# A change to a kernel

A Trainium2 kernel in raw Bass. Each change is traced through the code before it is run; then its result is given, and at the end why.

## The inputs

From the reference program:

~~~python
D_MODEL = 1024
BATCH = 1
SEQ = 256
DEPTH = 2
DEC_BATCH = 8
DEC_SEQ = 1
PAST_LEN = 1024
PAGE_SIZE = 128
BRANCH_W = D_MODEL // 2
HEAD_DIM = 64
ROPE_THETA = 500000.0
EPS = 1e-6
NEG = -1e30
FORCE = 1e9
Q_BLOCK = 128
HG_HEADS = 4
HG_K = BRANCH_W // HG_HEADS
HG_V = BRANCH_W // HG_HEADS
HG_CHUNK = 64
DSA_HEADS = BRANCH_W // HEAD_DIM
DSA_KV_HEADS = 2
IDX_HEADS = 8
IDX_DIM = 64
DSA_TOPK = 256
NSA_HEADS = BRANCH_W // HEAD_DIM
NSA_KV_HEADS = 2
CMP_BLOCK = 32
CMP_STRIDE = 16
CMP_HIDDEN = HEAD_DIM
SEL_BLOCK = 64
SEL_TOPN = 16
WINDOW = 512
DSA_KV_W = DSA_KV_HEADS * HEAD_DIM
NSA_KV_W = NSA_KV_HEADS * HEAD_DIM
IN_SPLITS = (
    HG_HEADS * HG_K, HG_HEADS * HG_K, HG_HEADS * HG_V, BRANCH_W,
    DSA_HEADS * HEAD_DIM, DSA_KV_W, DSA_KV_W, IDX_HEADS * IDX_DIM, IDX_DIM, IDX_HEADS, BRANCH_W,
    NSA_HEADS * HEAD_DIM, NSA_KV_W, NSA_KV_W, NSA_KV_W, NSA_KV_W, NSA_KV_W, NSA_KV_W, NSA_HEADS * 3, BRANCH_W,
    D_MODEL, D_MODEL, D_MODEL,
)
def setup_inputs(seed: int = 0) -> dict:
    key = jax.random.key(seed)
    ks = jax.random.split(key, 20)
    nrm = lambda k, shape, scale: scale * jax.random.normal(k, shape, jnp.float32)
    n_pages = PAST_LEN // PAGE_SIZE
    n_used = DEC_BATCH * n_pages
    n_phys = n_used + (n_used + 3) // 4
    page_table = jax.random.permutation(ks[2], n_phys)[:n_used].reshape(DEC_BATCH, n_pages).astype(jnp.int32)
    wc = min(WINDOW, PAST_LEN)
    return {
        'x_prompt': nrm(ks[0], (BATCH, SEQ, D_MODEL), 1.0),
        'x_sample': nrm(ks[1], (DEC_BATCH, DEC_SEQ, D_MODEL), 1.0),
        'cache_kv': nrm(ks[3], (DEPTH, n_phys, PAGE_SIZE, CACHE_W), 1.0),
        'page_table': page_table,
        'state_win': nrm(ks[4], (DEPTH, DEC_BATCH, wc, WIN_W), 1.0),
        'state_hgrn': nrm(ks[5], (DEPTH, DEC_BATCH, HG_HEADS, HG_K, HG_V), 0.3),
        'norm_g': 1.0 + nrm(ks[6], (DEPTH, D_MODEL), 0.02),
        'w_in': nrm(ks[7], (DEPTH, D_MODEL, IN_COLS), D_MODEL ** -0.5),
        'hgrn_lb_logits': nrm(ks[8], (DEPTH, HG_HEADS * HG_K), 0.5),
        'hgrn_onorm_g': 1.0 + nrm(ks[9], (DEPTH, HG_HEADS * HG_V), 0.02),
        'dsa_qk_norm_g': 1.0 + nrm(ks[10], (DEPTH, 2, HEAD_DIM), 0.02),
        'dsa_idx_k_norm_g': 1.0 + nrm(ks[11], (DEPTH, IDX_DIM), 0.02),
        'nsa_qk_norm_g': 1.0 + nrm(ks[12], (DEPTH, 4, HEAD_DIM), 0.02),
        'nsa_cmp_pe': nrm(ks[13], (DEPTH, 2, CMP_BLOCK, HEAD_DIM), 0.1),
        'nsa_cmp_w1': nrm(ks[14], (DEPTH, 2, CMP_BLOCK * HEAD_DIM, CMP_HIDDEN), (CMP_BLOCK * HEAD_DIM) ** -0.5),
        'nsa_cmp_b1': nrm(ks[15], (DEPTH, 2, CMP_HIDDEN), 0.01),
        'nsa_cmp_w2': nrm(ks[16], (DEPTH, 2, CMP_HIDDEN, HEAD_DIM), CMP_HIDDEN ** -0.5),
        'w_branch': nrm(ks[17], (DEPTH, 3, BRANCH_W, D_MODEL), BRANCH_W ** -0.5),
        'w_out': nrm(ks[18], (DEPTH, D_MODEL, D_MODEL), D_MODEL ** -0.5),
    }
def setup_inputs(seed=0):
    import zlib
    import numpy as np
    out = dict(_drawn_inputs(seed))
    spreads = {}
    factors = {'hgrn_onorm_g': 5.776,
     'dsa_qk_norm_g': 7.088,
     'dsa_idx_k_norm_g': 6.094,
     'nsa_qk_norm_g': 4.405,
     'nsa_cmp_pe': 5.228,
     'nsa_cmp_b1': 43.758}
    for name, (base, spread) in spreads.items():
        noise = np.random.default_rng([zlib.crc32(name.encode()), seed]).standard_normal(out[name].shape)
        drawn = base * np.exp(spread * noise) if base else spread * noise
        out[name] = jnp.asarray(drawn.astype(out[name].dtype))
    for name, factor in factors.items():
        out[name] = (out[name] * factor).astype(out[name].dtype)
    return out
~~~

## The kernel

This version passes the check below. Parts that the changes do not touch are left out, as marked.

~~~python
import numpy as np
import concourse.bass as bass
from concourse import mybir
from contextlib import ExitStack
F32 = mybir.dt.float32
I32 = mybir.dt.int32
ALU = mybir.AluOpType
ACT = mybir.ActivationFunctionType
AXX = mybir.AxisListType.X
D = 1024
LP = 256
NS = 8
# ... lines 13 to 33 left out
NU = NS * 4
# ... lines 35 to 171 left out
def hybrid_step(nc, x_prompt, x_sample, cache_kv, page_table, state_win, state_hgrn, norm_g, w_in,
# ... lines 173 to 176 left out
    with ctx:
# ... lines 178 to 254 left out
        S = at(14112, NS, 4, 128)
# ... lines 256 to 315 left out
        ps = ctx.enter_context(nc.psum_tensor("ps", [128, 8, 512], F32))
# ... lines 317 to 374 left out
        spill_out, back_in = [sem(f"spill_out{a}") for a in range(2)], [sem(f"back_in{a}") for a in range(2)]
# ... lines 376 to 382 left out
        cp_p = Steps("cp_p", ["h 0", "h 1", "out 0", "out 1", "s", "t", "o"] + [f"gb {c}" for c in range(3)])
# ... lines 384 to 386 left out
        pg_p = Steps("pg_p", sum([[f"T {u}"] + [f"s {u // 4 - 1}"] * (u >= 4 and u % 4 == 1) for u in range(NU)], []) + [f"s {NS - 1}"])
        pg_a = Steps("pg_a", [f"C {u}" for u in range(NU)])
        pg_v = Steps("pg_v", sum([[f"C {u}", f"D {u}"] + [f"W {u // 4}"] * (u % 4 == 3) for u in range(NU)], []))
# ... lines 390 to 447 left out
            return kD[0][:, s % 2, :].rearrange("p (n d) -> p n d", n=NPG) if a == 0 else kD[1][s % 2]
        def blocks_of(s, k, u):
            return cT[halves[u], s % 2, :, :, :].rearrange("p v t (g n) -> p v g n t", g=2)[:, :, :, 16 * k:16 * k + 16, :]
        def pairs_of(bank, g, u):
            return ps[halves[g], bank, :].rearrange("p (v n t u) -> p v n t u", v=2, t=ST, u=2)[:, :, :, :, u]
        def key_and_selected(pg, c):
            return bass.AP(pg.tensor, pg[:, c:c + 128].offset, [pg.ap[0], [576, 2], [1, 128]], runtime_checks=pg.runtime_checks)
        def page_numbers(engine, odd):
            return {(s, i): engine.value_load(pt[0:1, s * NPG + i:s * NPG + i + 1], min_val=0, max_val=cache_kv.shape[1] - 1)
                    for s in range(NS) for i in range(odd, NPG, 2)}
        def page_rows(l, page):
            return cache_kv[bass.ds(l, 1), bass.ds(page, 1), :, :].rearrange("a b p c -> p (a b) c")[:, 0]
        def load_index_keys(engine, l, pair, pages):
            u = pair % 2
            engine.wait_ge(skey_p.sem, skey_p(l, f"T {pair - 2}") if pair >= 2 else skey_p.before(l, f"T {pair + 2}"))
            for i in range(NPG):
                for h in range(2):
                    if (2 * pair + h, i) in pages:
                        engine.dma_start(ikst[:, u, i, h * HD:h * HD + HD], page_rows(l, pages[2 * pair + h, i])[:, 256:320])\
                            .then_inc(ik_in[u][i % 2], 16)
        def load_keys(engine, l, s, odd, pages):
            for k in range(4):
                u = s * 4 + k
                pg = page_rows(l, pages[s, 2 * k + odd])
                if s:
                    engine.wait_ge(pg_p.sem, pg_p(l, f"T {u - 4}"))
                    engine.wait_ge(pg_v.sem, pg_v(l, f"D {u - 4}"))
                engine.dma_start(kst[:, u % 4, odd, 0:128], pg[:, 0:128]).then_inc(page_in[u % 4][odd], 16)
                engine.dma_start(kst[:, u % 4, odd, 128:512], pg[:, 320:704]).then_inc(page_in[u % 4][odd], 16)
        def load_values(engine, l, s, odd, pages):
            for k in range(4):
                pg = page_rows(l, pages[s, 2 * k + odd])
                engine.dma_start(V[:, s, 2 * k + odd, :, :], key_and_selected(pg, 128)).then_inc(v_in[odd], 16)
        def first_keys(engine, l, odd, pages):
# ... lines 482 to 490 stand in the diff
        @block.sync
        def _(sp):
            sp.dma_start(cst[:, 0:NFIRST], const[:, 0:NFIRST]).then_inc(first_in, 16)
            for t in range(2):
                sp.dma_start(xr[:, t, :], x_prompt[0, t * 128:t * 128 + 128]).then_inc(x_in, 16)
            sp.dma_start(xsr, x_sample.rearrange("s o d -> s (o d)")).then_inc(x_in, 16)
            def small_loads(l):
                l1 = bass.ds(l, 1)
                sp.dma_start(norm_row, norm_g[l1, :].rearrange("a (k p) -> (a k) p", k=KD)).then_inc(small_in, 16)
                sp.dma_start(gho[:, :], hgrn_onorm_g[l1, :].rearrange("a (h v) -> v (a h)", h=4)).then_inc(small_in, 16)
                sp.dma_start(gains_row[0:2, :], dsa_qk_norm_g[l1].rearrange("a g d -> (a g) d")).then_inc(small_in, 16)
                sp.dma_start(gains_row[2:3, :], dsa_idx_k_norm_g[l1]).then_inc(small_in, 16)
                sp.dma_start(gains_row[3:7, :], nsa_qk_norm_g[l1].rearrange("a g d -> (a g) d")).then_inc(small_in, 16)
                sp.dma_start(pe_row, nsa_cmp_pe[l1].rearrange("a k s d -> s (a k) d")).then_inc(small_in, 16)
                sp.dma_start(b1[0:HD, :], nsa_cmp_b1[l1].rearrange("a k d -> d (a k)")).then_inc(small_in, 16)
                for i, (kv, c) in enumerate(((0, 0), (0, HD), (1, 0))):
                    sp.dma_start(w2[:, i, c:c + HD], nsa_cmp_w2[l, kv]).then_inc(small_in, 16)
            sp.wait_ge(init_done, 2)
            small_loads(0)
            for l in range(DEPTH):
                l1 = bass.ds(l, 1)
                def send(name):
                    slot = SLOT_AT[name][0]
                    at_ = STREAM.index(name)
                    if l and at_ < NSLOT:
                        sp.wait_ge(ga_p.sem, ga_p(l - 1, LAST_USE[LAST_IN_SLOT[slot]]))
                    if at_ >= NSLOT:
                        old = STREAM[at_ - NSLOT]
                        if old in SLAB_OF:
                            sp.wait_ge(proj_ready, l * NJOB + LAST_JOB[old])
                        elif old == "qr":
                            sp.wait_ge(pg_p.sem, pg_p(l, f"s {NS - 1}"))
                        elif old[0] == "m":
                            sp.wait_ge(mx_p.sem, mx_p(l, LAST_USE[old]))
                        else:
                            sp.wait_ge(ga_p.sem, ga_p(l, LAST_USE[old]))
                    for dst, src in slab_sources(name, l):
                        sp.dma_start(dst, src).then_inc(slab_in[slot], 16)
                for name in FRONT:
                    if name in SLAB_OF:
                        send(name)
                    if l == 0 and name == "iq0":
                        sp.dma_start(cst[:, NFIRST:], const[:, NFIRST:]).then_inc(consts_in, 16)
                        for i in range(DEPTH):
                            sp.dma_start(lbl[:, i, :], hgrn_lb_logits[i].rearrange("(h k) -> k h", h=4)).then_inc(lb_in, 16)
                        sp.dma_start(pt[:, :], page_table.rearrange("(o a) b -> o (a b)", o=1)).then_inc(pages_in, 16)
                if l == 0:
                    sp.wait_ge(pages_in, 16)
                    pages = page_numbers(sp, 0)
                load_index_keys(sp, l, 0, pages)
                for name in BACK[:3]:
                    send(name)
                load_index_keys(sp, l, 1, pages)
                for name in BACK[3:]:
                    send(name)
                load_index_keys(sp, l, 2, pages)
                load_index_keys(sp, l, 3, pages)
                for name in GATES[:3]:
                    send(name)
                sp.wait_ge(sidx_p.sem, sidx_p(l, "flat"))
                for h in range(4):
                    sp.dma_start(S[:, :, h, :], state_hgrn[l1, :, h].rearrange("a s k v -> k (a s) v")).then_inc(S_in, 16)
                for name in GATES[3:] + STREAM[len(SLABS):len(SLABS) + 3]:
                    send(name)
                for kv in range(2):
                    for k in range(2):
                        sp.dma_start(w1[:, kv, :, k * HD:k * HD + HD],
                                     nsa_cmp_w1[l, kv].rearrange("(k t q) c -> k q t c", k=2, t=ST)[k]).then_inc(w1_in, 16)
                for name in ("m03", "m10"):
                    send(name)
                sp.wait_ge(hg_out, l * 16 + 16)
                sp.wait_ge(hs_out, l * 16 + 16)
                for q in range(4):
                    sp.dma_start(gsel[32 * q:32 * q + 24], gate_rows.rearrange("r (n c) -> r n c", n=12)).then_inc(gsel_in, 16)
                for name in ("m11", "m12"):
                    send(name)
# ... lines 567 to 573 stand in the diff
                    if s:
                        load_keys(sp, l, s, 0, pages)
                    if s == 2:
                        sp.wait_ge(spill_out[0], l * 16 + 16)
                    sw = state_win[l1, bass.ds(s, 1), :, :].rearrange("a b (t p) c -> p (a b t) c", t=4)
# ... lines 579 to 590 stand in the diff
                    sp.wait_ge(dx_p.sem, dx_p(l, "x 0"))
                    sp.dma_start(sig[a], spill[a]).then_inc(back_in[a], 16)
                for name in STREAM[STREAM.index("b10"):]:
                    send(name)
                if l + 1 < DEPTH:
                    small_loads(l + 1)
            for t in range(2):
                sp.wait_ge(y_a.sem, y_a(0, f"y {t}"))
                sp.wait_ge(y_v.sem, y_v(0, f"y {t}"))
                for i in range(2):
                    sp.dma_start(y_prompt[0, i * 128:i * 128 + 128, t * 512:t * 512 + 512], xr[:, i, t * 512:t * 512 + 512]).then_inc(y_out, 16)
            sp.wait_ge(y_v.sem, y_v(0, "ys"))
            sp.dma_start(y_sample.rearrange("s o d -> s (o d)"), xsr).then_inc(y_out, 16)
            sp.wait_ge(y_out, 80)
        @block.gpsimd
        def _(pool):
            nc.gpsimd.memset(w2[:, :, :], 0.0)
            nc.gpsimd.memset(QF[:, :, :], 0.0)
            nc.gpsimd.memset(small_row[:, :], 0.0)
            nc.gpsimd.memset(QC[:, :, :], 0.0)
            nc.gpsimd.memset(HVs, 0.0)
            pool.drain().then_inc(init_done, 1)
            pool.wait_ge(pages_in, 16)
            pages = page_numbers(pool, 1)
            for l in range(DEPTH):
                l1 = bass.ds(l, 1)
                one = lambda ap: ap.rearrange("a t c -> (a t) c")
                pool.wait_ge(x_ready, l + 1)
                load_index_keys(pool, l, 0, pages)
                load_index_keys(pool, l, 1, pages)
                load_index_keys(pool, l, 2, pages)
                load_index_keys(pool, l, 3, pages)
                pool.wait_ge(rows_a.sem, rows_a(l, "rows"))
                for t in range(2):
                    pool.dma_start(one(p_rows[l1, 0, t * 128:t * 128 + 128, :]), row[:, t, :]).then_inc(rows_out, 16)
                    pool.dma_start(one(p_win[l1, 0, t * 128:t * 128 + 128, :]), wrow[:, t, :]).then_inc(rows_out, 16)
                pool.dma_start(one(s_rows[l1, :, 0, :]), row[0:NS, 2, :]).then_inc(rows_out, 16)
                pool.dma_start(one(s_win[l1, :, WIN - 1, :]), wrow[0:NS, 2, :]).then_inc(rows_out, 16)
                pool.dma_start(s_win[l1, :, 0:WIN - 1, :].rearrange("a s w c -> (a s) w c"),
                               state_win[l1, :, 1:WIN, :].rearrange("a s w c -> (a s) w c")).then_inc(win_out, 16)
                pool.wait_ge(hg_a.sem, hg_a(l, "sfin"))
                pool.dma_start(p_hgrn[l1, 0].rearrange("a h k v -> k (a h) v"), cb[:, :, 0:128]).then_inc(hg_out, 16)
                pool.wait_ge(hg_v.sem, hg_v(l, "sn 1"))
                pool.dma_start(s_hgrn[l1].rearrange("a s h k v -> k (a s) h v"), S[:, :, :, :]).then_inc(hs_out, 16)
                for u, h2 in enumerate(halves):
                    for kv, z in enumerate((Z_NCK, Z_NCV)):
                        for g, h in enumerate(halves):
                            nc.gpsimd.tensor_copy(XP[h2, kv, :, g * NPB:(g + 1) * NPB],
                                                  Z[h, z, 0:LP].rearrange("p (n t u) -> p t n u", t=ST, u=2)[:, :, :, u])
                        nc.gpsimd.tensor_copy(XP[h2, kv, :, 2 * NPB:], peT[h2, kv, :].rearrange("p (k t u) -> p t k u", t=ST, u=2)[:, :, :, u])
# ... lines 641 to 648 stand in the diff
                        for r in range(4):
                            for c in range(4):
                                nc.gpsimd.tensor_copy(QR[quarter[r], c].rearrange("p a (s x) -> p a s x", s=NS)[:, :, :, 0:NH],
                                                      QF[quarter[c], 1:3, :].rearrange("p a (s h) -> p a s h", s=NS))
                        pool.drain().then_inc(qr_in, 1)
                    pool.wait_ge(mx_a.sem, mx_a(l, f"m {8 * a + 7}"))
                    if l:
                        pool.wait_ge(back_in[a], l * 16)
                    pool.dma_start(spill[a], raw[a]).then_inc(spill_out[a], 16)
                    if a == 0:
                        first_keys(pool, l, 1, pages)
                        window_values(pool, l, 0)
                pool.wait_ge(cp_v.sem, cp_v(l, "prompt done"))
                pool.wait_ge(rows_out, l * 96 + 96)
                for s in range(NS):
                    if s:
# ... lines 665 to 673 stand in the diff
                    window_values(pool, l, s)
            pool.wait_ge(rows_out, DEPTH * 96)
            pool.wait_ge(win_out, DEPTH * 16)
            pool.wait_ge(hg_out, DEPTH * 16)
            pool.wait_ge(hs_out, DEPTH * 16)
        def is_T(job):
            return job[0] not in "VS"
        @block.tensor
        def _(pe):
            mm = nc.tensor.matmul
            def keep_busy(bank, n):
                for _ in range(n):
                    mm(ps[:, bank, 0:LT], idle[:, 0:128], idle, start=True, stop=True)
            pe.wait_ge(idle_set, 1)
            keep_busy(5, 9)
            pe.wait_ge(first_in, 16)
            pe.wait_ge(init_done, 2)
            def small_transposes(l):
                pe.wait_ge(small_in, l * 160 + 160)
                nc.tensor.transpose(ps[:, 7, 0:71], small_row[0:71, :], ident[0:71, 0:71]).then_inc(norm_p.sem, norm_p.mark("small"))
            def sum_squares(l, k):
                pe.wait_ge(norm_a.sem, norm_a(l, f"sq {k}"))
                last = mm(ps[:, 6, 0:LT], ones, SQX[:, k, :], start=(k == 0), stop=(k == KD - 1))
                if k == KD - 1:
                    last.then_inc(norm_p.sem, norm_p.mark("sum"))
            pe.wait_ge(x_in, 48)
            for k in range(KD):
                c = slice(k * 128, k * 128 + 128)
                for t in range(2):
                    nc.tensor.transpose(ps[:, k, t * 128:t * 128 + 128], xr[:, t, c], ident)
                nc.tensor.transpose(ps[:, k, LP:LT], xsr[:, c], ident[0:NS, 0:NS]).then_inc(nx_p.sem, nx_p.mark(f"xT {k}"))
            pe.wait_ge(nx_v.sem, nx_v(0, f"x {KD - 1}"))
            small_transposes(0)
            for k in range(KD):
                sum_squares(0, k)
            pe.sem_inc(skey_p.sem, skey_p.n)
            for l in range(DEPTH):
# ... lines 711 to 996 left out
                for kv in range(2):
                    for t in range(ST):
                        last = mm(ps[:, kv, 0:2 * NPB + 2], w1[:, kv, t, :], XP[:, kv, t, :], start=(t == 0), stop=(t == ST - 1))
                    last.then_inc(cp_p.sem, cp_p.mark(f"h {kv}"))
# ... lines 1001 to 1005 left out
                last.then_inc(cp_p.sem, cp_p.mark("out 0"))
# ... lines 1007 to 1009 left out
                last.then_inc(cp_p.sem, cp_p.mark("out 1"))
# ... lines 1011 to 1016 left out
                last.then_inc(cp_p.sem, cp_p.mark("s"))
# ... lines 1018 to 1025 left out
                last.then_inc(cp_p.sem, cp_p.mark("t"))
# ... lines 1027 to 1033 left out
                last.then_inc(cp_p.sem, cp_p.mark("o"))
                pe.wait_ge(gsel_in, l * 64 + 64)
                pe.wait_ge(cp_v.sem, cp_v(l, "nb"))
                for c in range(3):
# ... lines 1038 to 1042 left out
                    last.then_inc(cp_p.sem, cp_p.mark(f"gb {c}"))
# ... lines 1044 to 1048 left out
                def page_scores(s):
                    pe.wait_ge(pg_v.sem, pg_v(l, f"W {s}"))
# ... lines 1051 to 1053 left out
                                out = ps[quarter[2 * a + s // 4], r, 0:(NPG + 4 * a) * 32].rearrange("p (n j) -> p n j", j=32)
                                last = mm(out, queries_of(r, c, a, s), block_keys(s, a)[quarter[r], :, 32 * c:32 * c + 32],
                                          start=s % 4 == 0 and c == 0, stop=s % 4 == 3 and c == 3)
                    last.then_inc(pg_p.sem, pg_p.mark(f"s {s}"))
                def taken_from(u):
                    pe.wait_ge(pg_v.sem, pg_v(l, f"C {u}"))
                    pe.wait_ge(pg_a.sem, pg_a(l, f"C {u}"))
                def compress(s, part):
                    if part == 0:
                        taken_from(4 * s + 3)
                        if s >= 2:
                            pe.wait_ge(dc_a.sem, dc_a(l, f"c {s - 2}"))
                    kv = part // 2
                    for t in range(4 * (part % 2), 4 * (part % 2) + 4):
                        last = mm(ps[:, 6 + s % 2, kv * 128:(kv + 1) * 128], w1[:, kv, t, :], cT[:, s % 2, kv, t, :], start=(t == 0), stop=(t == ST - 1))
                    if part == 3:
                        last.then_inc(dc_p.sem, dc_p.mark(f"h {s}"))
                def compressed(s):
                    pe.wait_ge(dc_a.sem, dc_a(l, f"hid {s}"))
                    b = 6 + s % 2
                    for x in range(2):
                        mm(ps[:, b, 256:256 + NCS], w2[:, x, :], hid[:, 0, x, :], start=(x == 0), stop=(x == 1))
                    for x in range(2):
                        last = mm(ps[0:NCS, b, 320 + HD * x:384 + HD * x], hid[:, 1, x, :], w2[:, 2, 0:HD], start=True, stop=True)
                    last.then_inc(dc_p.sem, dc_p.mark(f"w {s}"))
                pe.wait_ge(qr_in, l + 1)
                for u in range(NU):
                    s, j = u // 4, u % 4
                    for e in range(2):
                        pe.wait_ge(page_in[j][e], (l * NS + s + 1) * 32)
                    if u >= 2:
                        taken_from(u - 2)
                    for a, c in enumerate((128, 256)):
                        for i in range(2):
                            o = a * 256 + i * 128
# ... lines 1089 to 1095 stand in the diff
                            page_scores(s - 1)
                for part in range(2):
                    compress(NS - 1, part)
                page_scores(NS - 1)
                for part in range(2, 4):
                    compress(NS - 1, part)
                compressed(NS - 2)
                for a, (h, c) in enumerate(((halves[0], 0), (halves[1], 0), (halves[0], NS))):
                    mm(ps[h, 5, c:c + NS], QF[:, 1 + min(a, 1), :], kn[:, a, :], start=True, stop=True)
                pe.wait_ge(sidx_v.sem, sidx_v(l, "left out"))
                mm(ps[0:ROWS, 5, 32:33], K("seq_rows")[eight[3]], dropped[eight[3], NQ:NQ + 1], start=True, stop=True)
                pe.wait_ge(dc_a.sem, dc_a(l, "scores"))
                for q in range(4):
                    last = mm(ps[0:ROWS, (0, 1, 2, 4)[q], 0:NQ], K("seq_rows")[eight[q]], dropped[eight[q], 0:NQ], start=True, stop=True)
                last.then_inc(dc_p.sem, dc_p.mark("new"))
                pe.wait_ge(dc_a.sem, dc_a(l, f"c {NS - 2}"))
                mix(6)
                compressed(NS - 1)
                pe.wait_ge(dc_a.sem, dc_a(l, f"c {NS - 1}"))
                for b in range(NS):
                    last = mm(ps[0:ROWS, 3, 0:NCS], QC[:, 1, b * ROWS:(b + 1) * ROWS], ckd[:, b, :], start=(b == 0), stop=(b == NS - 1))
                last.then_inc(dc_p.sem, dc_p.mark("s cmp"))
                mix(6, after=17)
                pe.wait_ge(dc_v.sem, dc_v(l, "n cmp"))
                nc.tensor.transpose(ps[0:NCS, 4, 0:ROWS], sc4[0:ROWS, 0:NCS], ident[0:ROWS, 0:ROWS]).then_inc(dc_p.sem, dc_p.mark("t cmp"))
                pe.wait_ge(dc_a.sem, dc_a(l, "t cmp"))
                mm(ps[halves[1], 3, 0:NSEL], PTc[0:NCS, :], K("cover", NCS), start=True, stop=True).then_inc(dc_p.sem, dc_p.mark("imp"))
                pe.wait_ge(dc_v.sem, dc_v(l, "ptx cmp"))
                for b in range(NS):
                    mm(ps[0:ROWS, 7, 0:128], PTcx[:, b * ROWS:(b + 1) * ROWS], CV[0:NCS, b, :], start=(b == 0), stop=(b == NS - 1))
                pe.wait_ge(dc_v.sem, dc_v(l, "imp"))
                mm(ps[halves[1], 3, 0:NSEL], K("group_sum")[halves[1], :], dr[halves[1], 0:NSEL], start=True, stop=True)\
                    .then_inc(dc_p.sem, dc_p.mark("group imp"))
                mix(6, after=18)
                mix(5)
# ... lines 1131 to 1212 left out
        def _(act):
            A = nc.scalar.activation
            def copy(out, in_, scale=1.0):
                return A(out, in_, ACT.Copy, scale=scale)
# ... lines 1217 to 1221 left out
            for l in range(DEPTH):
# ... lines 1223 to 1233 left out
                def evacuate(name, only=None):
                    for j, job in enumerate(SLAB_OF[name][2]):
# ... lines 1236 to 1244 left out
                        if job[0] == "S":
                            for i in range(4):
                                last = copy(HVs[eight[i], :], ps[eight[i], n % 2, 0:128])
                            last.then_inc(proj_free, 1)
                            continue
                        if name == "ikw":
                            b, i, _ = SQUARES[Z_IK]
                            for h in halves:
                                copy(Z[h, Z_IK, :], ps[0:HD, n % 2, 0:LT])
                                A(SQ[b][h, i, :], ps[0:HD, n % 2, 0:LT], ACT.Square)
                            copy(Z[0:56, Z_IW, :], ps[HD:120, n % 2, 0:LT]).then_inc(proj_free, 1)
                            continue
                        if job[0] == "Y":
                            copy(Y[:, job[1] // 4, job[1] % 4, :], src).then_inc(proj_free, 1)
                            continue
                        if job[1] in SQUARES and job[0] == "T":
                            b, i, group = SQUARES[job[1]]
                            copy(Z[:, job[1], :], src)
# ... lines 1263 to 1271 left out
                        copy(dst[:, 0:2, o:o + w], ps[:, n % 2, :].rearrange("p (t c) -> p t c", t=2)[:, :, 0:w]).then_inc(proj_free, 1)
# ... lines 1273 to 1275 left out
                        copy(dst[0:NS, 2, o:o + w], ps[0:NS, (n + 1) % 2, 0:w]).then_inc(proj_free, 1)
# ... lines 1277 to 1291 left out
                for t in range(3):
                    n = 128 if t < 2 else NS
                    b = 2 + 2 * t
                    copy(row[0:n, t, 0:448], ps[0:n, b, 0:448])
                    copy(row[0:n, t, 448:832], ps[0:n, b + 1, 0:384])
                    copy(wrow[0:n, t, 0:128], ps[0:n, b + 1, 384:512])
# ... lines 1298 to 1300 left out
                copy(iwP, ps[:, 2, 0:2 * NH].rearrange("p (t h) -> p t h", t=2), IW_SCALE).then_inc(pidx_a.sem, pidx_a.mark("iw"))
                evacuate("hq0", 1)
                act.wait_ge(sidx_p.sem, sidx_p(l, "iwb"))
                copy(iwB[0:NS, :], ps[0:NS, 3, 0:64], IW_SCALE)
# ... lines 1305 to 1311 left out
                def take_keys(pair):
# ... lines 1313 to 1315 left out
                    copy(ikT[:, pair % 2, :].rearrange("p (b c) -> p b c", b=2), ps[:, 2 + 2 * (pair % 2):4 + 2 * (pair % 2), :])\
# ... lines 1317 to 1351 left out
                copy(AT[:, 2, :, :], ps[:, 6, :].rearrange("p (h t) -> p h t", h=4)).then_inc(hg_a.sem, hg_a.mark("far"))
                evacuate(*next(gates))
                act.wait_ge(hg_p.sem, hg_p(l, "o"))
                for t in range(2):
                    last = copy(HO[:, :, t * 128:t * 128 + 128], ps[:, 6 + t, :].rearrange("p (h t) -> p h t", h=4))
# ... lines 1357 to 1359 left out
                copy(M_[:, 1, :].rearrange("p (b c) -> p b c", b=2), ps[:, 2:4, :]).then_inc(hg_a.sem, hg_a.mark("kfT"))
                act.wait_ge(hg_p.sem, hg_p(l, "kd"))
                copy(HK[all4], ps[all4, 5, 0:128]).then_inc(hg_a.sem, hg_a.mark("kd"))
                evacuate(*next(gates))
                act.wait_ge(hg_p.sem, hg_p(l, "sfin"))
                copy(cb[:, :, 0:128], ps[:, 4, :].rearrange("p (h v) -> p h v", h=4)).then_inc(hg_a.sem, hg_a.mark("sfin"))
# ... lines 1366 to 1369 left out
                copy(od[all4], ps[all4, 5, 128:256]).then_inc(hg_a.sem, hg_a.mark("od"))
                act.wait_ge(hg_p.sem, hg_p(l, "odT"))
                copy(HO[:, :, seq_cols], ps[:, 4, 0:128].rearrange("p (h s) -> p h s", h=4)[:, :, 0:NS]).then_inc(hg_a.sem, hg_a.mark("odT"))
# ... lines 1373 to 1394 left out
                for a in range(3):
                    for t, g in GH:
# ... lines 1397 to 1404 left out
                        copy(PT[t][:, g, :].rearrange("p (b c) -> p b c", b=n), ps[:, b:b + n, :]).then_inc(at_a.sem, at_a.mark(f"pt {a}{t}{g}"))
                    if a < 2:
                        exps(a + 1)
                for kv in range(2):
                    act.wait_ge(cp_p.sem, cp_p(l, f"h {kv}"))
                    copy(hB[:, kv, :], ps[HD:128, kv, 0:2 * NPB + 2]).then_inc(cp_a.sem, cp_a.mark(f"hb {kv}"))
                silu_gates(slice(2, 3))
                for kv in range(2):
                    act.wait_ge(cp_v.sem, cp_v(l, f"sum {kv}"))
                    A(hidP[:, kv, :], hS[:, kv, 0:2 * NPB], ACT.Silu, bias=hbias[0:HD, kv:kv + 1]).then_inc(cp_a.sem, cp_a.mark(f"hid {kv}"))
                take(2)
                for kv in range(2):
                    act.wait_ge(cp_p.sem, cp_p(l, f"out {kv}"))
                    if kv == 0:
                        last = copy(ckP[:, 0:NCP], ps[:, 4, 0:NCP])
                    else:
                        last = copy(cvP[0:NCP, :], ps[0:NCP, 5, 0:128])
                    last.then_inc(cp_a.sem, cp_a.mark(f"out {kv}"))
                take(3)
                take(2)
                act.wait_ge(cp_v.sem, cp_v(l, "s"))
                A(SC, SC, ACT.Exp).then_inc(cp_a.sem, cp_a.mark("e"))
                take(3)
                take(2)
                act.wait_ge(cp_p.sem, cp_p(l, "t"))
                copy(PTC[0:NCP].rearrange("p h t -> p (h t)").rearrange("p (b c) -> p b c", b=4), ps[0:NCP, 0:4, :]).then_inc(cp_a.sem, cp_a.mark("t"))
                for q in range(4):
                    last = A(nbs[32 * q:32 * q + 24, :], Z[32:56, Z_IW, :], ACT.Exp, scale=-1.0)
                last.then_inc(cp_a.sem, cp_a.mark("nb"))
                for bank in (7, 5, 6, 7):
                    take(bank)
                def shift(s):
                    act.wait_ge(dc_p.sem, dc_p(l, f"h {s}"))
                    copy(hbd, ps[HD:128, 6 + s % 2, 0:256].rearrange("p (x n) -> p x n", x=4)[:, :, 1:]).then_inc(dc_a.sem, dc_a.mark(f"hb {s}"))
                def hidden(s):
                    act.wait_ge(dc_v.sem, dc_v(l, f"sum {s}"))
                    for kv in range(2):
                        last = A(hid[:, kv], hsd[:, 2 * kv:2 * kv + 2, :], ACT.Silu, bias=hbias[0:HD, kv:kv + 1])
                    last.then_inc(dc_a.sem, dc_a.mark(f"hid {s}"))
                def take_compressed(s):
# ... lines 1445 to 1466 stand in the diff
                    rows = slice(HD, 128) if a else slice(0, 128)
                    copy(x.rearrange("p (n r j) -> p r n j", n=n, r=4),
                         ps[rows, 0:4, a * 256:a * 256 + n * 32].rearrange("p r (n j) -> p r n j", n=n), SCALE)
                act.drain().then_inc(dc_a.sem, dc_a.mark("scores"))
                shift(NS - 1)
                take_compressed(NS - 2)
                take(6)
                hidden(NS - 1)
                take_compressed(NS - 1)
                act.wait_ge(dc_v.sem, dc_v(l, "s cmp"))
                A(sc4[0:ROWS, 0:NCS], sc4[0:ROWS, 0:NCS], ACT.Exp, bias=st[0:ROWS, 40:41], accum_out=sa[0:ROWS, 40:41])
                act.drain().then_inc(dc_a.sem, dc_a.mark("e cmp"))
                take(6)
                act.wait_ge(dc_p.sem, dc_p(l, "t cmp"))
                copy(PTc[0:NCS, :], ps[0:NCS, 4, 0:ROWS]).then_inc(dc_a.sem, dc_a.mark("t cmp"))
                take(6)
                act.wait_ge(dc_v.sem, dc_v(l, "masked"))
                A(SW[0:ROWS, 0:WIN + 1], SW[0:ROWS, 0:WIN + 1], ACT.Exp, bias=st[0:ROWS, 44:45], accum_out=sa[0:ROWS, 44:45])
                act.drain().then_inc(dc_a.sem, dc_a.mark("e w"))
                A(SS[:, 0:PAST + 1], SS[:, 0:PAST + 1], ACT.Exp, bias=st[:, 43:44], accum_out=sa[:, 43:44])
                act.drain().then_inc(dc_a.sem, dc_a.mark("e"))
                take(5)
                act.wait_ge(dc_p.sem, dc_p(l, "PT"))
                for i in range(2):
                    copy(PTd[:, 8 * i:8 * i + 8, :].rearrange("p i r -> p (i r)"), ps[:, 2 + 4 * i, :])
                copy(PTd[:, 16:20, :].rearrange("p i r -> p (i r)"), ps[:, 4, 0:256])
                copy(pn8, ps[0:NS, 4, 256:448])
                act.drain().then_inc(dc_a.sem, dc_a.mark("PT"))
                take(3)
                act.drain()
                for a in range(3):
                    if a < 2:
                        act.wait_ge(back_in[a], l * 16 + 16)
                        x = sig[a]
# ... lines 1501 to 1505 left out
            for t in range(2):
                act.wait_ge(y_p.sem, y_p(0, f"y {4 * t + 3}"))
                copy(xr[:, 0, t * 512:t * 512 + 512], ps[:, 4 + t, :]).then_inc(y_a.sem, y_a.mark(f"y {t}"))
        @block.vector
        def _(ve):
# ... lines 1511 to 1550 left out
            for l in range(DEPTH):
# ... lines 1552 to 1834 left out
                ve.wait_ge(cp_p.sem, cp_p(l, "s"))
# ... lines 1836 to 1840 left out
                RED(st[:, 0:16].rearrange("p (t h) -> p t h", t=2), SC, AXX, ALU.max)
                ve.drain()
                scb = SC.rearrange("p t h c -> p (t h) c")
                TT(scb, scb, st[:, 0:16].unsqueeze(2).to_broadcast([128, 16, NCP]), ALU.subtract).then_inc(cp_v.sem, cp_v.mark("s"))
                ve.wait_ge(cp_a.sem, cp_a(l, "e"))
                RED(st[:, 16:32].rearrange("p (t h) -> p t h", t=2), SC, AXX, ALU.add)
                ve.drain()
                nc.vector.reciprocal(st[:, 32:48], st[:, 16:32])
                ve.drain()
                TT(scb, scb, st[:, 32:48].unsqueeze(2).to_broadcast([128, 16, NCP]), ALU.mult)
                ve.drain()
                TT(SC, SC, K("cmp_mul").rearrange("p (t c) -> p t c", t=2).unsqueeze(2).to_broadcast([128, 2, NH, NCP]), ALU.mult)\
                    .then_inc(cp_v.sem, cp_v.mark("n"))
                best_of_pairs()
                sort_pairs()
                threshold()
                ve.wait_ge(cp_a.sem, cp_a(l, "nb"))
                TS(nbs[0:120, :], nbs[0:120, :], 1.0, None, ALU.add)
                ve.drain()
                nc.vector.reciprocal(nbs[0:120, :], nbs[0:120, :]).then_inc(cp_v.sem, cp_v.mark("nb"))
                ve.wait_ge(cp_p.sem, cp_p(l, "o"))
                for g, r in enumerate(halves):
                    for t in range(2):
                        TC(OC[r, 0, :, t * 128:t * 128 + 128], ps[r, 4 + 2 * g + t, :].rearrange("p (j t) -> p j t", j=4))
                ve.drain().then_inc(cp_v.sem, cp_v.mark("ev"))
                for c in range(3):
                    ve.wait_ge(cp_p.sem, cp_p(l, f"gb {c}"))
                    TT(OC[:, c], ps[:, 0:4, 0:LP], OC[:, c], ALU.mult)
                    TC(gbs[:, 4 * c:4 * c + 4, :], ps[:, 0:4, seq_cols])
                    ve.drain().then_inc(cp_v.sem, cp_v.mark(f"gb {c}"))
                    if c:
                        TT(OC[:, 0], OC[:, 0], OC[:, c], ALU.add)
                        ve.drain()
                TT(Y[:, 2, :, 0:LP], Y[:, 2, :, 0:LP], OC[:, 0], ALU.mult)
                ve.drain().then_inc(cp_v.sem, cp_v.mark("prompt done"))
# ... lines 1876 to 1888 stand in the diff
                        ve.wait_ge(pg_p.sem, pg_p(l, f"s {s - 2}"))
                    for a, c in enumerate((0, 384)):
                        last = nc.vector.transpose(block_keys(s, a)[:, 2 * j:2 * j + 2, :], kst[:, j, :, c:c + 128])
                    last.then_inc(pg_v.sem, pg_v.mark(f"D {w}"))
                    if j == 3:
                        ve.wait_ge(win_in[s % 2], (l * 4 + s // 2 + 1) * 16)
                        nc.vector.transpose(block_keys(s, 1)[:, NPG:NPG + 4, :], kws[s % 2]).then_inc(pg_v.sem, pg_v.mark(f"W {s}"))
                        if s:
                            join(s - 1)
                    if w == 2:
                        compared()
                    if w == 4:
                        limits()
# ... lines 1902 to 1907 stand in the diff
                own = K("own_s")
                dn, dw = dr[:, 24:24 + NS], dr[0:ROWS, 32:32 + NS]
                TT(dn, ps[:, 5, 0:NS], own, ALU.mult)
                TT(dw, ps[0:ROWS, 5, NS:2 * NS], own[0:ROWS], ALU.mult)
                x = SS[0:ROWS, 0:PAST].rearrange("p (q c) -> p q c", q=4)
                STT(x[:, 0:3], ps[0:ROWS, 0:3, 0:NQ], NEG, x[:, 0:3], ALU.mult, ALU.add)
                STT(x[:, 3], ps[0:ROWS, 4, 0:NQ], NEG, x[:, 3], ALU.mult, ALU.add)
                ve.memset(SW[0:ROWS, 0:1], NEG)
                ve.drain()
                RED(st[:, 49:50], dn, AXX, ALU.add)
                RED(st[0:ROWS, 50:51], dw, AXX, ALU.add)
                ve.drain()
                TS(SS[:, PAST:PAST + 1], st[:, 49:50], SCALE, None, ALU.mult)
                TS(SW[0:ROWS, WIN:WIN + 1], st[0:ROWS, 50:51], SCALE, None, ALU.mult)
                ve.drain()
                x = SS[0:ROWS, PAST:PAST + 1]
                STT(x, ps[0:ROWS, 5, 32:33], NEG, x, ALU.mult, ALU.add)
                RED(st[0:ROWS, 44:45], SW[0:ROWS, 0:WIN + 1], AXX, ALU.max, negate=True)
                ve.wait_ge(dc_p.sem, dc_p(l, "s cmp"))
                c4, c40 = sc4[0:ROWS, 0:NCS], st[0:ROWS, 40:41]
                TS(c4, ps[0:ROWS, 3, 0:NCS], SCALE, None, ALU.mult)
                ve.drain()
                RED(c40, c4, AXX, ALU.max, negate=True).then_inc(dc_v.sem, dc_v.mark("s cmp"))
                ve.wait_ge(dc_a.sem, dc_a(l, "e cmp"))
                nc.vector.reciprocal(c40, sa[0:ROWS, 40:41])
                ve.drain()
                TS(c4, c4, c40, None, ALU.mult).then_inc(dc_v.sem, dc_v.mark("n cmp"))
                ve.wait_ge(dc_a.sem, dc_a(l, "t cmp"))
                TC(PTcx.rearrange("p (b x) -> p b x", b=NS)[:, :, 0:NH], PTc[0:NCS].rearrange("p (b h) -> p b h", b=NS))\
                    .then_inc(dc_v.sem, dc_v.mark("ptx cmp"))
                lo = halves[1]
                ve.wait_ge(dc_p.sem, dc_p(l, "imp"))
                d17 = dr[lo, 0:NSEL]
                TC(d17, ps[lo, 3, 0:NSEL]).then_inc(dc_v.sem, dc_v.mark("imp"))
                ve.wait_ge(dc_p.sem, dc_p(l, "group imp"))
# ... lines 1943 to 2047 left out
~~~

## The check

Each version is built for the chip and then run in the instruction-level simulator with its race detector on. The run must end, and the outputs must be finite and agree with the reference within bounds. A version can fail by a data race, a semaphore race, a deadlock, NaN or inf, wrong values, a read of memory that it has not written, or a refusal by the build. The simulator fills memory that was never written with NaN and refuses most reads of bytes that still belong to an earlier tile. The race detector takes semaphore waits and drains, with what follows from them, as order. Queue order serves between TensorE's matmuls and transposes, except in the row-tile case below; on another engine it does not order a compute instruction's write after an earlier compute instruction's read, whatever the distance. It also counts as data races, when nothing orders them, two engines on one PSUM bank and 32-partition quadrant, reads included; two matmuls from different row tiles of one tiling mode into one bank and quadrant; and two Pool instructions in which different Q7 cores both read or both write the same 16 partitions, the cores being counted from each operand's start partition. A wait on an engine's compute instruction covers its earlier compute instructions. Most reads of SBUF or PSUM bytes last written under another tensor's name are refused, padding included.

## Change 1, to the kernel above

~~~diff
--- before.py
+++ after.py
@@ -482,9 +482,6 @@
             engine.wait_ge(at_p.sem, at_p(l, "o 21"))
             load_keys(engine, l, 0, odd, pages)
             load_values(engine, l, 0, odd, pages)
-        def second_values(engine, l, odd, pages):
-            engine.wait_ge(cp_p.sem, cp_p(l, "s"))
-            load_values(engine, l, 1, odd, pages)
         def window_values(engine, l, s):
             sw = state_win[l, s].rearrange("(t p) c -> p t c", t=4)
             engine.dma_start(Vw[:, s, :, :], sw[:, :, 128:256]).then_inc(v_in[1], 16)
@@ -567,7 +564,6 @@
                 first_keys(sp, l, 0, pages)
                 for name in ("m13", "m20"):
                     send(name)
-                second_values(sp, l, 0, pages)
                 send("m21")
                 sp.wait_ge(cp_v.sem, cp_v(l, "prompt done"))
                 for s in range(NS):
@@ -579,12 +575,14 @@
                     if s >= 2:
                         sp.wait_ge(pg_v.sem, pg_v(l, f"W {s - 2}"))
                     sp.dma_start(kws[s % 2], sw[:, :, 0:128]).then_inc(win_in[s % 2], 16)
-                    if s in (3, 5):
-                        load_values(sp, l, s // 2 + 1, 0, pages)
+                for s in range(1, 4):
+                    load_values(sp, l, s, 0, pages)
                 sp.wait_ge(dc_p.sem, dc_p(l, "h 7"))
                 for s in range(4, NS):
                     load_values(sp, l, s, 0, pages)
-                for name in ("m22", "m23", "b00", "b01"):
+                    if s == 5:
+                        send("m22")
+                for name in ("m23", "b00", "b01"):
                     send(name)
                 for a in range(2):
                     sp.wait_ge(spill_out[a], l * 16 + 16)
@@ -641,8 +639,6 @@
                 pool.drain().then_inc(windows, 1)
                 for a in range(2):
                     if a:
-                        second_values(pool, l, 1, pages)
-                        window_values(pool, l, 1)
                         pool.wait_ge(mx_p.sem, mx_p(l, "m 13"))
                         nc.gpsimd.memset(QR[:, :, :, :], 0.0)
                         pool.drain()
@@ -665,9 +661,9 @@
                         load_keys(pool, l, s, 1, pages)
                     if s == 2:
                         pool.wait_ge(spill_out[0], l * 16 + 16)
-                    if s in (3, 5):
-                        load_values(pool, l, s // 2 + 1, 1, pages)
-                        window_values(pool, l, s // 2 + 1)
+                for s in range(1, 4):
+                    load_values(pool, l, s, 1, pages)
+                    window_values(pool, l, s)
                 pool.wait_ge(dc_p.sem, dc_p(l, "h 7"))
                 for s in range(4, NS):
                     load_values(pool, l, s, 1, pages)
@@ -1089,7 +1085,7 @@
                             last = nc.tensor.transpose(ps[:, 4 + u % 2, o:o + 128], kst[:, j, i, c:c + 128], ident)
                     last.then_inc(pg_p.sem, pg_p.mark(f"T {u}"))
                     if s:
-                        if j == 2 and s >= 2:
+                        if j == 3 and s >= 2:
                             compressed(s - 2)
                         compress(s - 1, j)
                         if j == 1:
@@ -1445,22 +1441,22 @@
                     act.wait_ge(dc_p.sem, dc_p(l, f"w {s}"))
                     copy(ckd[:, s, :], ps[:, 6 + s % 2, 256:256 + NCS])
                     copy(CV[0:NCS, s, :], ps[0:NCS, 6 + s % 2, 320:448]).then_inc(dc_a.sem, dc_a.mark(f"c {s}"))
-                act.wait_ge(spill_out[1], l * 16 + 16)
                 for w in range(NU):
                     s, j = w // 4, w % 4
                     act.wait_ge(pg_p.sem, pg_p(l, f"T {w}"))
                     if s >= 2 and j == 0:
                         act.wait_ge(dc_p.sem, dc_p(l, f"h {s - 2}"))
-                    for u in range(2):
-                        last = copy(blocks_of(s, j, u)[:, :, 1], pairs_of(4 + w % 2, 1, u))
+                    for g, u in ((1, 0), (1, 1), (0, 1))[:2 + j % 2]:
+                        last = copy(blocks_of(s, j, u)[:, :, g], pairs_of(4 + w % 2, g, u))
                     last.then_inc(pg_a.sem, pg_a.mark(f"C {w}"))
-                    if s >= 2 and j == 0:
+                    if s >= 2 and j == 1:
                         hidden(s - 2)
                     if s >= 2 and j == 3:
                         take_compressed(s - 2)
                     if s and j == 3:
                         shift(s - 1)
                 hidden(NS - 2)
+                act.wait_ge(spill_out[1], l * 16 + 16)
                 act.wait_ge(pg_p.sem, pg_p(l, f"s {NS - 1}"))
                 for a, x in ((0, SS[:, 0:PAST]), (1, SW[0:ROWS, 0:WIN])):
                     n = (NPG, 4)[a]
@@ -1876,13 +1872,12 @@
                 def join(s):
                     ve.wait_ge(dc_a.sem, dc_a(l, f"hb {s}"))
                     TT(hsd, ps[0:HD, 6 + s % 2, 0:256].rearrange("p (x n) -> p x n", x=4)[:, :, 0:NCS], hbd, ALU.add).then_inc(dc_v.sem, dc_v.mark(f"sum {s}"))
-                ve.wait_ge(spill_out[0], l * 16 + 16)
                 for w in range(NU):
                     s, j = w // 4, w % 4
                     if s >= 2 and j == 0:
                         ve.wait_ge(dc_p.sem, dc_p(l, f"h {s - 2}"))
                     ve.wait_ge(pg_p.sem, pg_p(l, f"T {w}"))
-                    for u in range(2):
+                    for u in range(2 - j % 2):
                         last = TC(blocks_of(s, j, u)[:, :, 0], pairs_of(4 + w % 2, 0, u))
                     last.then_inc(pg_v.sem, pg_v.mark(f"C {w}"))
                     if s >= 2 and j == 0:
@@ -1902,6 +1897,7 @@
                     if w == 6:
                         dropped_ties()
                 join(NS - 1)
+                ve.wait_ge(spill_out[1], l * 16 + 16)
                 ve.memset(PTcx, 0.0)
                 ve.wait_ge(dc_a.sem, dc_a(l, "scores"))
                 ve.wait_ge(dc_p.sem, dc_p(l, "new"))
~~~

### Trace

1. Hunks in order.
- a. `second_values` removed, with its wait on `cp_p` "s"; touches `V[:, 1]`, `v_in`.
- b. SP: the call to it removed.
- c. SP: value loads for s = 1..3 move after the key loop; `send("m22")` moves into the s = 4..7 loop.
- d. Pool: `second_values` and `window_values(pool, l, 1)` removed from a = 1.
- e. Pool: value and window loads for s = 1..3 move after the key loop; `V`, `Vw`, `v_in[1]`.
- f. PE: `compressed(s - 2)` moves from j == 2 to j == 3; banks 6, 7; `dc_a` "hid".
- g. ACT: wait on `spill_out[1]` moves behind the loop; a third copy (g = 0, u = 1) at odd j from bank `4 + w % 2` into `cT`; `hidden(s - 2)` moves from j == 0 to j == 1.
- h. DVE: wait on `spill_out[0]` removed; one copy at odd j instead of two.
- i. DVE: wait on `spill_out[1]` added before `ve.memset(PTcx, 0.0)`.

2. Hunks g and h, PSUM reads. `pairs_of(bank, g, u)` reads `ps[halves[g], bank, :]`. The definition of `halves` is left out; its printed uses (`for g, r in enumerate(halves)`, and `rows = slice(HD, 128)` beside `ps[halves[1], 3, ...]`) treat it as two partition halves, 0..63 and 64..127.
- Before: ACT read only g = 1, DVE only g = 0, so one bank was read in separate quadrants.
- w = 0 (j = 0, bank 4): ACT does (1,0), (1,1); DVE does u = 0, 1 with g = 0. Quadrants 2, 3 against 0, 1; no overlap.
- w = 1 (j = 1, bank 5): `[:2 + 1]` gives ACT (1,0), (1,1), (0,1). The third reads `ps[halves[0], 5, :]`. DVE runs `range(1)`: u = 0, reading `ps[halves[0], 5, :]`. Both use the same `halves[0]` and the same bank, whatever the slice is.
- w = 17 (j = 1) and w = 31 (j = 3) repeat this on bank 5.

3. Is anything ordering the two reads at w = 1?
- ACT before its copies: `act.wait_ge(pg_p.sem, pg_p(l, f"T {w}"))`. The wait on `dc_p` "h" applies only at j == 0, s >= 2.
- DVE before its copy: `ve.wait_ge(pg_p.sem, pg_p(l, f"T {w}"))`.
- PE issues "T 1" after the `page_in[1][e]` waits; `taken_from(u - 2)` starts at u = 2. At s = 0 those page loads skip the `if s:` waits, so "T 1" carries no knowledge of a "C 1" mark.
- ACT's first wait on DVE inside the loop is "sum 0" in `hidden(0)` at w = 9, after the copies of that trip. DVE's first printed wait on ACT is "hb 0" in `join(0)` at w = 7. `compared()` comes at w = 2, after the copy of w = 1.
- Both marks "C 1" are consumed by PE alone, at u = 3.
So neither read follows the other. The Trainium skill, "PSUM — Partial Sum Buffer", states that a ScalarE read and a VectorE read of one bank and quadrant collide, even on disjoint columns. The differing u (alternate columns) therefore gives no protection, and the check counts such a pair as a data race. This holds at w = 1 of layer 0 on every schedule.

4. Coverage of `cT`. At odd j the four (g, u) blocks are: DVE (0,0); ACT (1,0), (1,1), (0,1). All four are written. DVE writes `cT[halves[0]]` at g = 0, ACT writes the same partitions at g = 1 and `cT[halves[1]]` at both; the elements are disjoint. `compress(s, 0)` runs `taken_from(4 * s + 3)`, which waits on both engines. The new operand is a PSUM read on ACT into SBUF, of the same shape as its neighbours, and is legal. `last` still carries "C w" on each engine.

5. Deadlock from hunks f and g? Run s = 2.
- PE at u = 11: `taken_from(9)`, "T 11", then `compressed(0)` waits "hid 0".
- ACT at w = 9: marks "C 9", then `hidden(0)` waits "sum 0". DVE gives it in `join(0)` at w = 7, which waits "hb 0"; ACT's `shift(0)` at w = 7 waits "h 0", given by `compress(0, 3)` at u = 7. All earlier trips.
- ACT at w = 11: `take_compressed(0)` waits "w 0" from PE at u = 11; then `shift(1)` waits "h 1", which PE gives right after, at u = 11.
- PE `compress(2, 0)` at u = 12 waits "c 0", given at w = 11.
Last trip: `hidden(5)` at w = 29, `compressed(5)` at u = 31. No cycle appears.

6. Mark order. `dc_p`: at j == 3 `compressed(s - 2)` precedes `compress(s - 1, 3)`, so the order remains "w s-2", then "h s-1". `dc_a`: "hid s-2", "c s-2", "hb s-1" as before. The lists are left out, but the issue order is unchanged. `hid` reuse: `hidden(1)` at w = 13 follows ACT's wait on "w 0" at w = 11. `hsd` reuse: `join(1)` at w = 11 waits "hb 1", an ACT mark later than `hidden(0)`, which closes it.

7. Hunks a to e. The removed wait was `cp_p` "s". The moved loads follow the wait on `cp_v` "prompt done" on both queues; DVE reaches that mark after `ve.wait_ge(cp_p.sem, cp_p(l, "s"))`, so the order is kept. Loads for s = 1..3 also sit behind the `s == 2` wait on `spill_out[0]`. Counts per layer: s = 0, 1..3, 4..7 give 8 × 4 loads on `v_in[0]` and 8 × 4 + 8 on `v_in[1]`, the same totals as before. The PE waits on `v_in` are left out. `send("m22")` keeps its place in the stream order and still follows the wait on "h 7".

8. Removed `spill_out` waits. They ordered ACT and DVE writes in the loop behind the DMA reading `raw[a]`. The new waits cover `SS`, `SW` and `PTcx`. For the loop's writes: `load_keys(pool, l, 1, ...)` and later come after both spills are issued. From s = 3 on, the page loads follow the wait on `spill_out[0]`. Whether `cT`, `kD`, `hbd`, `hsd`, `hid`, `ckd` or `CV` share bytes with `raw[a]` depends on the `at(...)` lines, which are left out. This remains an open second race.

9. Weighing. The PSUM conflict of steps 2 and 3 is certain: ACT and DVE both read `ps[halves[0], 5]` at w = 1 with only a common wait on "T 1". The spill overlap of step 8 is only possible and would also be a data race. No deadlock, count mismatch or illegal operand was found ahead of it. The forecast is a data race on bank 5.

Verdict before the run: it fails with a data race (chance of passing: 4 in 100).

### Result

The version failed with a data race.

~~~text
PsumBankConflict: PSUM bank conflict (core 0): Activation READ(ps) and the earlier DVE READ(ps) both use PSUM bank 5, partitions 0-31, and nothing orders them: the earlier instruction is DVE instruction #439 and engine Activation is only synchronized with DVE instructions through #434.
Prior Instruction I-11037 : DVE TensorCopy wait:S[pg_p]>=2 out=[dt.float32@arena_set+8208:[[30680, 64], [1024, 2], [1, 16], [128, 8]]] in=[dt.float32@ps_set+2560:[[4096, 64], [2, 256]]]  update:S[pg_v]++1
Current Instruction I-9413 : ACT Activation out=[dt.float32@arena_set+1971728:[[30680, 64], [1024, 2], [1, 16], [128, 8]]] in=[dt.float32@ps_set+2561:[[4096, 64], [2, 256]], 0, 1, 0] func=ActivationFunctionType.Copy  update:S[pg_a]++1
~~~

## Trying a fix

Steps 2 and 3 found it: at w = 1, offsets 2560 (DVE, u = 0) and 2561 (Activation, third copy) lie in bank 5; neither read waits for the other (#439 against #434). Every odd trip repeats it; the third copy needs DVE's "C w", which keeps the new split.

~~~diff
--- before.py
+++ after.py
@@ -1448,4 +1448,6 @@
                         act.wait_ge(dc_p.sem, dc_p(l, f"h {s - 2}"))
                     for g, u in ((1, 0), (1, 1), (0, 1))[:2 + j % 2]:
+                        if g == 0:
+                            act.wait_ge(pg_v.sem, pg_v(l, f"C {w}"))
                         last = copy(blocks_of(s, j, u)[:, :, g], pairs_of(4 + w % 2, g, u))
                     last.then_inc(pg_a.sem, pg_a.mark(f"C {w}"))
~~~

ACT's lower-half read now follows DVE's read of the same bank, and DVE's next use of the bank in the loop follows "T w+2", for which PE takes both "C w" marks. DVE gives "C w" before "D w" and before `join`, so no printed cycle arises, and no count changes. The moved `spill_out` waits stay open: the page value loads no longer inherit ACT's wait on `spill_out[1]`, and a likely overlap with `raw` in left-out lines could show next. Chance of passing: 64 in 100.

The patched version passed the check.

The check passed with the third copy ordered behind DVE's "C w"; the patched version was not run on a chip. The patch cures the fault. It gives up the overlap of ACT's third copy with DVE's copy at odd j, but keeps the new split and ACT's two `halves[1]` copies free. The guess about a `raw` overlap, which rested on left-out lines, brought no race in this check. The other hunks were not tested alone.

## Why change 1 failed

The check's terms and the Trainium skill, "PSUM — Partial Sum Buffer", decide the case: two engines may not access one bank and quadrant at once, reads and disjoint columns included. Before the change the split protected these lines: ACT read `halves[1]` only, DVE `halves[0]` only. By that page a chip is harmed when the two reads overlap: `PSUM_COLLISION`, status 1004 and wrong read data (not run).

The trace in hindsight. Steps 2 and 3 decided it: the pair, bank 5 and trip w = 1 match the message. Step 2 inferred `halves` from its uses; the message's 64-partition operands agree. Steps 6 and 7 rested partly on left-out mark lists and `v_in` waits. Step 8's doubt over the moved `spill_out` waits rested on left-out `at(...)` lines, and its words "open second race" were not borne out: the patched version keeps those moves, and the detector found no race there.

To carry over. When a PSUM evacuation copy moves from one engine to another, list bank and partition quadrant for each engine's reads per trip. A common wait on the same producer does not by itself order two engines against each other, and accesses to interleaved columns in one bank and quadrant still need an order between them, by a semaphore wait directly or through another engine.
